# A change to a kernel

A Trainium2 kernel in raw Bass. Each change is traced through the code before it is run; then its result is given, and at the end why.

## The inputs

From the reference program:

~~~python
D_MODEL = 1024
BATCH = 1
SEQ = 512
DEPTH = 1
CHUNK = 64
N_HEADS = D_MODEL // 128
HEAD_DIM = 64
ATT_W = N_HEADS * HEAD_DIM
Q_BLOCK = 128
CONV_C = D_MODEL // 2
CONV_K = 31
PEER_HEADS = 8
PEER_DK = 128
PEER_DHALF = PEER_DK // 2
N_KEYS = 128
N_EXPERTS = N_KEYS * N_KEYS
PEER_TOPK = 16
PEER_BLOCK = 128
ALPHA = (2.0 * DEPTH) ** 0.25
BETA = (8.0 * DEPTH) ** -0.25
LN_EPS = 1e-5
SPLIT_SIZES = (ATT_W, ATT_W, ATT_W, N_HEADS, CONV_C, CONV_C, D_MODEL, D_MODEL)
IN_WIDTH = int(sum(SPLIT_SIZES))
kernel_name = "hybrid_fox_conformer_peer_block"
_drawn_inputs = setup_inputs
def setup_inputs(seed: int = 0) -> dict:
    key = jax.random.key(seed)
    ks = jax.random.split(key, 24)
    f32 = jnp.float32
    nrm = lambda k, shp: jax.random.normal(k, shp, f32)
    L, D = DEPTH, D_MODEL
    return {
        "x": nrm(ks[0], (BATCH, SEQ, D)),
        "c": nrm(ks[1], (BATCH, D)),
        "w_mod": nrm(ks[2], (L, D, 6 * D)) * (0.5 * D ** -0.5),
        "b_mod": nrm(ks[3], (L, 6 * D)) * 0.02,
        "w_in": nrm(ks[4], (L, D, IN_WIDTH)) * D ** -0.5,
        "b_f": jax.random.uniform(ks[5], (L, N_HEADS), f32, 1.0, 5.0),
        "conv_w": nrm(ks[6], (L, CONV_K, CONV_C)) * CONV_K ** -0.5,
        "conv_b": nrm(ks[7], (L, CONV_C)) * 0.02,
        "conv_ln_g": 1.0 + 0.02 * nrm(ks[8], (L, CONV_C)),
        "conv_ln_b": 0.02 * nrm(ks[9], (L, CONV_C)),
        "w_attn_out": nrm(ks[10], (L, ATT_W, D)) * (ATT_W ** -0.5 * BETA),
        "w_conv_out": nrm(ks[11], (L, CONV_C, D)) * (CONV_C ** -0.5 * BETA),
        "w_out": nrm(ks[12], (L, D, D)) * (D ** -0.5 * BETA),
        "ln1_g": 1.0 + 0.02 * nrm(ks[13], (L, D)),
        "ln1_b": 0.02 * nrm(ks[14], (L, D)),
        "peer_wq": nrm(ks[15], (L, D, PEER_HEADS * PEER_DK)) * D ** -0.5,
        "peer_sub_keys": nrm(ks[16], (L, 2, N_KEYS, PEER_DHALF)) * PEER_DHALF ** -0.5,
        "peer_u": nrm(ks[17], (L, N_EXPERTS, D)) * D ** -0.5,
        "peer_v": nrm(ks[18], (L, N_EXPERTS, D)) * BETA,
        "ln2_g": 1.0 + 0.02 * nrm(ks[19], (L, D)),
        "ln2_b": 0.02 * nrm(ks[20], (L, D)),
    }
def setup_inputs(seed=0):
    import zlib
    import numpy as np
    out = dict(_drawn_inputs(seed))
    spreads = {}
    factors = {'conv_b': 3.061, 'conv_ln_g': 3.967, 'conv_ln_b': 4.261, 'ln2_g': 2.835, 'ln2_b': 2.949}
    for name, (base, spread) in spreads.items():
        noise = np.random.default_rng([zlib.crc32(name.encode()), seed]).standard_normal(out[name].shape)
        drawn = base * np.exp(spread * noise) if base else spread * noise
        out[name] = __import__('jax').numpy.asarray(drawn.astype(out[name].dtype))
    for name, factor in factors.items():
        out[name] = (out[name] * factor).astype(out[name].dtype)
    return out
~~~

## The kernel

This version passes the check below. Parts that the changes do not touch are left out, as marked.

~~~python
from contextlib import ExitStack
import concourse.bass as bass
from concourse import mybir
F32 = mybir.dt.float32
F32R = mybir.dt.float32r
I32 = mybir.dt.int32
U32 = mybir.dt.uint32
ALU = mybir.AluOpType
ACT = mybir.ActivationFunctionType
AX = mybir.AxisListType.X
P = 128
D = 1024
T = 512
KD = D // P
TT = T // P
HEADS = 8
DH = 64
AW = HEADS * DH
AT = AW // P
CC = 512
CT = CC // P
TAPS = 31
PH = 8
NK = 128
TOPK = 16
MODT = 6 * D // P
EPS = 1e-5
# ... lines 28 to 34 stand in the diff
STREAM = [("mod", 0), ("mod", 8), ("mod", 1), ("mod", 9), ("w", 0), ("mod", 2), ("w", 1), ("mod", 10), ("w", 2)]
for _m in range(3, 8):
# ... lines 37 to 45 stand in the diff
GR = 8
TD = TT - 1
TN = TD * P
TB = 32
# ... lines 50 to 84 left out
def build(nc, x, cb, b_modc, w_modt, wblk, b_fc, conv_wc, conv_vec, keys_t, u_t, u_tab, v_tab, rows, out):
    with ExitStack() as ctx:
        KB = 1024
        base = (nc.sbuf_base + 31) // 32 * 32
        def sb(name, shape, dt, kb):
            return nc.alloc_sbuf_tensor_at(name, shape, dt, offset=base + int(kb * KB))
        def sem(name):
            return ctx.enter_context(nc.semaphore(name))
        bank = [ctx.enter_context(nc.psum_tensor(f"bank{i}", [P, 512], F32)) for i in range(8)]
        act_hi = sb("act_hi", [P, KD, T], F32R, 0)
        act_lo = sb("act_lo", [P, KD, T], F32R, 16)
        raw = sb("raw", [P, RAW, D], F32, 32)
# ... lines 97 to 101 left out
        prob = sb("prob", [P, 1280], F32, 72)
        probT = sb("probT", [P, TT, T], F32, 77)
        qa = sb("qa", [DH + 2, HEADS, T], F32, 88)
        ka = sb("ka", [DH + 2, HEADS, T], F32, 104)
        att_hi = sb("att_hi", [P, AT, T], F32R, 88)
        att_lo = sb("att_lo", [P, AT, T], F32R, 96)
        cvn_hi = sb("cvn_hi", [P, CT, T], F32R, 104)
        cvn_lo = sb("cvn_lo", [P, CT, T], F32R, 112)
        vals = sb("vals", [P, TT, AW], F32, 120)
        sg = sb("sg", [P, 2, T], F32, 128)
        rows1 = sb("rows1", [P, 3, D], F32, 120)
        hc = sb("hc", [P, CT, T + TAPS - 1], F32, 132)
        conv = sb("conv", [P, CT, T], F32, 141)
        ga = sb("ga", [P, KD, T], F32, 149)
        gb = sb("gb", [P, KD, T], F32, 165)
        xn = sb("xn", [P, TT, D], F32, 149)
        uraw = sb("uraw", [P, KD, T], F32, 165)
# ... lines 119 to 125 stand in the diff
        x2s = sb("x2s", [P, D], F32, 100)
        sc2 = sb("sc2", [P, 2 * PH, NK], F32, 112)
        stage = sb("stage", [P, 2, NK, TB], F32, 120)
        eq = sb("eq", [P, 2, TOPK, NCAND], F32, 192)
# ... lines 130 to 134 left out
        ring = sb("ring", [P, RING, D], F32, 152)
# ... lines 136 to 167 left out
        convw = small("convw", [P, CT, TAPS], F32)
        convv = small("convv", [P, 3, CT], F32)
        bf = small("bf", [HEADS, 1], F32)
# ... lines 171 to 173 left out
        att_s = small("att_s", [P, 4, TT], F32)
# ... lines 175 to 181 left out
        mask = sb("mask", [P, T], F32, 85.5)
# ... lines 183 to 199 left out
        small_in = sem("small_in")
        x_in = [sem(f"x_in{t}") for t in range(TT)]
        c_in = sem("c_in")
        raw_in = [sem(f"raw_in{i}") for i in range(RAW)]
        raw_free = sem("raw_free")
        blk_hi = sem("blk_hi")
        blk_mm = sem("blk_mm")
# ... lines 207 to 209 left out
        const_r = sem("const_r")
# ... lines 211 to 219 left out
        a_lo = sem("a_lo")
        z_act = sem("z_act")
        z_dve = sem("z_dve")
        f_log = sem("f_log")
# ... lines 224 to 230 stand in the diff
        s_mm = sem("s_mm")
        nmax = sem("nmax")
        p_exp = sem("p_exp")
        p_norm = sem("p_norm")
        pT_mm = sem("pT_mm")
        pT_sb = sem("pT_sb")
        o_mm = sem("o_mm")
        o_sb = sem("o_sb")
        scale_r = sem("scale_r")
# ... lines 240 to 246 stand in the diff
        conv_q = sem("conv_q")
        conv_v = sem("conv_v")
        conv_s = sem("conv_s")
        conv_y = sem("conv_y")
# ... lines 251 to 292 left out
        u_in = [sem(f"u_in{i}") for i in range(RAW)]
# ... lines 294 to 311 left out
        class Chain:
            def __init__(self, eng, s):
                self.eng, self.s, self.n = eng, s, 0
            def link(self, ins):
                self.n += 1
                ins.then_inc(self.s, 1)
                self.eng.wait_ge(self.s, self.n)
# ... lines 319 to 331 left out
        Y_BANK = (0, 2, 6, 4)
        def pv_bank(g, half, t):
            if half == 0:
                return bank[2 + t]
# ... lines 336 to 344 stand in the diff
            if last:
                m = last[-1]
                if m in by_dve:
                    pe.wait_ge(z_dve, by_dve.index(m) + 1)
                else:
                    pe.wait_ge(z_act, by_act.index(m) + 1)
        def tri(q):
            return P * q * (q + 1) // 2
# ... lines 353 to 360 left out
        def _(sp):
            sp.dma_start(cs[:], cb.broadcast_to([P, D])).then_inc(c_in, 16)
            for s in range(RAW):
                sp.dma_start(raw[:, s, :], w_modt[STREAM[s][1]]).then_inc(raw_in[s], 16)
                sp.dma_start(xres[:, s, :], x[s * P:(s + 1) * P, :]).then_inc(x_in[s], 16)
            for dst, src in ((bmod[:], b_modc), (bf[:], b_fc), (convw[:], conv_wc), (convv[:], conv_vec)):
                sp.dma_start(dst, src).then_inc(small_in, 16)
            def stream(s):
                kind, n = STREAM[s]
# ... lines 370 to 382 stand in the diff
            for side in range(2):
                sp.dma_start(keys[side * DH:(side + 1) * DH, side * NK:(side + 1) * NK],
                             keys_t[side]).then_inc(small_in, 16)
            def load_u(c):
# ... lines 387 to 399 stand in the diff
            def zero(z):
                per = ZEROS * TB // P
                part = gates_dram[z // per, :, z % per * (NK // per):(z % per + 1) * (NK // per), :]
                sp.dma_start(part.rearrange("p (a i) t -> p a (i t)", a=2),
                             zeros[:].unsqueeze(1).broadcast_to([P, 2, HALF])).then_inc(zero_out, 16)
            for c in range(PRE):
                load_u(c)
                if c == 1:
                    sp.wait_ge(zero_r, 1)
# ... lines 409 to 412 left out
            def load_g(q):
                need(sp, w_mul, 4 * q - 4)
                c = chunk(4 * q)
                sp.dma_start(gring[:, q % 2], gates_dram[:, :, c:c + 4, :].rearrange("b p i t -> p b i t")
                             ).then_inc(g_in[q % 2], 16)
            def load_back(pr):
                m = chunk(2 * pr) // 4
                sp.wait_ge(u_mm, CH)
                sp.wait_ge(w_mul, 2 * pr - 4)
                sp.wait_ge(gel_out[m % 2], 16 * (m // 2 + 1))
                sp.dma_start(gback[:, pr % 3], gel_dram[m, :, 2 * (pr % 2):2 * (pr % 2) + 2, :]
                             ).then_inc(back_in[pr % 3], 16)
            for i in range(2):
                sp.wait_ge(stage_out[i], 16 * (LAID * NBT // 16))
            for k in range(VR):
                load_v(0, k, 0)
            sp.wait_ge(gate_add, 16 * SLOTS)
# ... lines 430 to 452 left out
            for g in range(NG):
                if g == ROW_GROUP:
                    sp.wait_ge(x1_out, 16)
                    sp.dma_start(xfin[:, 0:TD, :], x1_dram[1:TT].rearrange("t p d -> p t d")).then_inc(x1_in, 16)
                    sp.dma_start(xfin[:, TD, :], x1_dram[0]).then_inc(x1_in, 16)
                    for i in range(2):
                        sp.dma_start(rows2[:, 1 + i, :], rows[2 + i:3 + i].broadcast_to([P, D])).then_inc(fin_in, 16)
# ... lines 460 to 464 left out
            for i, t in enumerate((TD, 0, 1)):
                sp.wait_ge(y_p, i + 1)
                r = (t + 1) % TT * P
                sp.dma_start(out[r:r + P, :], xfin[:, t, :]).then_inc(y_out, 16)
            for half in range(2):
                sp.wait_ge(y_r, half + 1)
                cut = slice(half * HALF, (half + 1) * HALF)
                sp.dma_start(out[TD * P:TT * P, cut], xfin[:, TD - 1, cut]).then_inc(y_out, 16)
            sp.wait_ge(y_out, 16 * (TT + 1))
        @block.gpsimd
        def _(pool):
            ch = Chain(pool, pch)
            ch.link(nc.gpsimd.memset(ident[:], 0.0))
            ch.link(nc.gpsimd.affine_select(out=ident[:], in_=ident[:], compare_op=ALU.not_equal, fill=1.0,
# ... lines 479 to 483 left out
            ch.link(nc.gpsimd.memset(hc[:, :, 0:TAPS - 1], 0.0))
            ch.link(nc.gpsimd.memset(qa[DH:DH + 2, :, :], 1.0))
            nc.gpsimd.memset(ka[DH:DH + 2, :, :], 1.0).then_inc(const_r, 1)
# ... lines 487 to 504 stand in the diff
            for i in range(2):
                pool.dma_start(rows1[:, 1 + i, :], rows[i:i + 1].broadcast_to([P, D])).then_inc(row_in, 16)
            pool.wait_ge(blk_mm, O0)
            nc.gpsimd.memset(keys[:], 0.0).then_inc(const_r, 1)
            pool.wait_ge(conv_mm, 2)
            nc.gpsimd.memset(zeros[:], 0.0).then_inc(zero_r, 1)
            def gain_bias(dst, src, rows_of, t):
                ch.link(nc.gpsimd.tensor_tensor(src[:, t, :], src[:, t, :], rows_of[:, 1, :], ALU.mult))
                return nc.gpsimd.tensor_tensor(dst[:, t, :], src[:, t, :], rows_of[:, 2, :], ALU.add)
# ... lines 514 to 528 left out
            def low_u(c):
                pool.wait_ge(u_hi, c + 1)
                nc.gpsimd.tensor_tensor(wlo[:, c % SPL, :], raw[:, c % RAW, :], whi[:, c % SPL, :].bitcast(F32),
                                        ALU.subtract).then_inc(u_lo_pool, 1)
            def scatter(n):
# ... lines 534 to 538 left out
                pool.indirect_dma_start(
                    out=gates_flat, out_offset=bass.IndirectOffsetOnAxis(ap=selS[:, n:n + 1], axis=0),
                    in_=selW[:, n:n + 1], in_offset=None, compute_op=ALU.add).then_inc(gate_add, 16)
# ... lines 542 to 565 left out
            for i, t in enumerate((TD, 0, 1)):
                pool.wait_ge(xa_r, 6 + i + 1)
                nc.gpsimd.tensor_tensor(xfin[:, t, :], acc[:, t, :], rows2[:, 2, :], ALU.add).then_inc(y_p, 1)
        @block.scalar
        def _(act):
            ch = Chain(act, ach)
            def hi(n):
                s = AT_STREAM[("w", n)]
                act.wait_ge(raw_in[s % RAW], 16 * (s // RAW + 1))
                need(act, blk_mm, n - SPL + 1 if n > SPL else 0)
                nc.scalar.activation(w_parts(n)[0][:, :], raw[:, s % RAW, :], ACT.Copy).then_inc(blk_hi, 1)
            def root(done, ts=slice(0, TT)):
                act.wait_ge(var_r, done)
                nc.scalar.activation(sq[:, 1, ts], sq[:, 0, ts], ACT.Sqrt).then_inc(dev_r, 1)
            def modulated(sh, sc, first, biased):
                for kd in range(KD):
                    act.wait_ge(mod_r, biased + (kd if first == 0 else 0) + 1)
                    act.wait_ge(xT_mm, first + kd + 1)
                    nc.scalar.activation(uraw[:, kd, :], bank[kd][:, :], ACT.Identity,
                                         scale=modc[:, sc + kd:sc + kd + 1],
                                         bias=modc[:, sh + kd:sh + kd + 1]).then_inc(u_raw, 1)
                    act.wait_ge(u_raw, first + kd + 1)
                    nc.scalar.activation(act_hi[:, kd, :], uraw[:, kd, :], ACT.Copy).then_inc(a_hi, 1)
            def scaled(dst, src, t):
                return nc.scalar.activation(dst[:, t, :], src[:, t, :], ACT.Identity, scale=sq[:, 2, t:t + 1],
                                            bias=sq[:, 3, t:t + 1])
# ... lines 592 to 598 left out
            hi(1)
            hi(2)
            modulated(0, 8, 0, 0)
            hi(3)
# ... lines 603 to 626 stand in the diff
                    nc.scalar.activation(sg[:, i % 2, :], bank[z_bank[n]][:, :], ACT.Sigmoid).then_inc(z_act, 1)
            def exp_tile(h, q):
# ... lines 629 to 635 stand in the diff
                                     bank[6 + q % 2][:, 0:P * (q + 1)].rearrange("p (k c) -> p k c", c=P),
                                     ACT.Copy).then_inc(pT_sb, 1)
            def head_out(h):
                act.wait_ge(o_mm, h + 1)
                nc.scalar.activation(attT[(h % 2) * DH:(h % 2 + 1) * DH, h // 2, :], bank[3][0:DH, :],
                                     ACT.Copy).then_inc(o_sb, 1)
            def gate_tile(n):
                act.wait_ge(blk_mm, n + 1)
                m = (n - G0) % KD
                nc.scalar.activation((ga if n < G0 + KD else gb)[:, m, :], bank[z_bank[n]][:, :],
                                     ACT.Sigmoid).then_inc(z_act, 1)
# ... lines 647 to 649 left out
            for h in range(HEADS):
                n = G0 + 2 * h
# ... lines 652 to 670 left out
            for i in range(CT):
                act.wait_ge(conv_c, i + 1)
                nc.scalar.activation(hc[:, i, 0:T], conv[:, i, :], ACT.Square).then_inc(conv_q, 1)
# ... lines 674 to 676 left out
            nc.scalar.activation(rbc[:, 2, :], rbc[:, 1, :], ACT.Exp, scale=-0.5).then_inc(conv_s, 1)
            hi(Y0 + 4)
            for i in range(CT):
                act.wait_ge(conv_y, i + 1)
                nc.scalar.activation(conv[:, i, :], conv[:, i, :], ACT.Silu, bias=convv[:, 2, i:i + 1],
                                     scale=convv[:, 1, i:i + 1]).then_inc(conv_a, 1)
                act.wait_ge(conv_a, i + 1)
                nc.scalar.activation(cvn_hi[:, i, :], conv[:, i, :], ACT.Copy).then_inc(part_hi, 1)
# ... lines 685 to 702 left out
            for n in range(W0, NBLK):
                if n + 2 < NBLK:
                    hi(n + 2)
                act.wait_ge(blk_mm, n + 1)
                nc.scalar.activation(qT[:, n - W0, :], bank[(n - W0) % 2][:, :], ACT.Copy).then_inc(z_act, 1)
# ... lines 708 to 712 left out
            def part_u(c):
                act.wait_ge(u_in[c % RAW], 16 * (c // RAW + 1))
                need(act, u_mm, c - SPL + 1)
                nc.scalar.activation(whi[:, c % SPL, :], raw[:, c % RAW, :], ACT.Copy).then_inc(u_hi, 1)
# ... lines 717 to 724 left out
            def ahead(c):
# ... lines 726 to 806 left out
            for i, t in enumerate((TD, 0, 1, 2)):
                if i:
                    root(5 + i, slice(t, t + 1))
                if i < 3:
                    act.wait_ge(scale_r, 5 + i)
                    nc.scalar.activation(acc[:, t, :], acc[:, t, :], ACT.Copy,
                                         scale=sq[:, 2, t:t + 1]).then_inc(xa_r, 1)
        @block.vector
        def _(dve):
            ch = Chain(dve, dch)
            link = ch.link
            done = [0]
            def until(n):
                while done[0] <= AT_STREAM[("w", n)]:
                    entry()
            def entry():
                s = done[0]
                kind, n = STREAM[s]
                dve.wait_ge(raw_in[s % RAW], 16 * (s // RAW + 1))
                if kind == "mod":
                    nc.vector.scalar_tensor_tensor(out=raw[:, s % RAW, :], in0=raw[:, s % RAW, :], scalar=1.0,
                                                   in1=cs[:], op0=ALU.mult, op1=ALU.mult,
                                                   accum_out=modc[:, n:n + 1]).then_inc(raw_free, 1)
                else:
                    dve.wait_ge(blk_hi, n + 1)
                    high, low = w_parts(n)
                    nc.vector.tensor_tensor(low[:, :], raw[:, s % RAW, :], high[:, :].bitcast(F32),
                                            ALU.subtract).then_inc(raw_free, 1)
                done[0] += 1
            def bn(src, t, i):
                return nc.vector.bn_stats(stats[:, t, i, :], src[:, t, i * HALF:(i + 1) * HALF])
            def scales(last, roots, between=lambda: None, shift=True, ts=slice(0, TT), meanwhile=None):
# ... lines 839 to 843 left out
                nc.vector.tensor_scalar(sq[:, 0, ts], mv[:, ts, 1], EPS, None, ALU.add).then_inc(var_r, 1)
# ... lines 845 to 859 left out
            def centred(dst, src, rows_of, t):
                return nc.vector.scalar_tensor_tensor(out=dst[:, t, :], in0=src[:, t, :], scalar=mv[:, t, 0:1],
                                                      in1=rows_of[:, 1, :], op0=ALU.subtract, op1=ALU.mult)
            def finished(dst, src, rows_of, t, cut=slice(0, D)):
                return nc.vector.scalar_tensor_tensor(out=dst[:, t, cut], in0=src[:, t, cut],
                                                      scalar=sq[:, 2, t:t + 1], in1=rows_of[:, 2, cut],
                                                      op0=ALU.mult, op1=ALU.add)
            def low_part(kd, before):
                dve.wait_ge(a_hi, before + kd + 1)
                nc.vector.tensor_tensor(act_lo[:, kd, :], uraw[:, kd, :], act_hi[:, kd, :].bitcast(F32),
                                        ALU.subtract).then_inc(a_lo, 1)
            def bias(m, n, one):
                link(nc.vector.tensor_tensor(modc[:, m:m + n], modc[:, m:m + n], bmod[:, m:m + n], ALU.add))
                if one:
                    link(nc.vector.tensor_scalar(modc[:, m:m + n], modc[:, m:m + n], 1.0, None, ALU.add))
            dve.wait_ge(cs_r, 1)
            for t in range(TT):
                entry()
# ... lines 878 to 880 left out
            scales(last, 1, entry)
            scaled(xn, xres, 0)
            scaled(xn, xres, 1).then_inc(xn_r, 1)
            dve.wait_ge(small_in, 64)
            link(nc.vector.tensor_scalar(bmod[:, 8:16], bmod[:, 8:16], 1.0, None, ALU.add))
            until(2)
            for kd in range(KD + 1):
                if kd < KD:
                    while done[0] <= AT_STREAM[("mod", 8 + kd)]:
                        entry()
                    dve.wait_ge(raw_free, done[0])
                    both = modc[:, kd:kd + 9:8]
# ... lines 893 to 942 stand in the diff
                if k == 0:
                    nc.vector.tensor_scalar(conv[:, i, :], hc[:, i, 0:T], convw[:, i, 0:1], convv[:, 0, i:i + 1],
                                            ALU.mult, ALU.add).then_inc(conv_d, 1)
                else:
                    dve.wait_ge(conv_d, j - DC + 1)
# ... lines 948 to 960 stand in the diff
                score_max(h, 1)
                prob_norm(h, 0)
                prob_norm(h, 1)
# ... lines 964 to 975 stand in the diff
            def diagonals(dst, m0):
                for m in range(KD):
                    last = nc.vector.tensor_scalar(dst[:, m, :], ident[:], modc[:, m0 + m:m0 + m + 1], None, ALU.mult)
                last.then_inc(g_dg, 1)
            att_part(AT - 1)
            until(Y0 + 2)
            def merge(j, g, n):
                dve.wait_ge(blk_mm, n + 1)
                for r in range(2):
# ... lines 985 to 991 stand in the diff
                nc.vector.tensor_tensor(conv[:, i, :], conv[:, i, :], bank[4][:, :], ALU.subtract).then_inc(conv_c, 1)
            merge(0, ga, Y0)
            until(Y0 + 3)
            dve.wait_ge(conv_mm, 2)
            nc.vector.tensor_scalar(rbc[:, 0, :], bank[5][:, :], EPS, None, ALU.add).then_inc(conv_v, 1)
            merge(1, ga, Y0 + 1)
# ... lines 998 to 1000 left out
            link(nc.vector.tensor_scalar(rbc[:, 3, :], rbc[:, 3, :], -0.5, 1.5, ALU.mult, ALU.add))
            link(nc.vector.tensor_tensor(rbc[:, 2, :], rbc[:, 2, :], rbc[:, 3, :], ALU.mult))
            for i in range(CT):
                nc.vector.tensor_tensor(conv[:, i, :], conv[:, i, :], rbc[:, 2, :], ALU.mult).then_inc(conv_y, 1)
            until(Y0 + 4)
            for i in range(CT):
                dve.wait_ge(part_hi, AT + i + 1)
                nc.vector.tensor_tensor(cvn_lo[:, i, :], conv[:, i, :], cvn_hi[:, i, :].bitcast(F32),
                                        ALU.subtract).then_inc(part_lo, 1)
            merge(2, ga, Y0 + 2)
            until(Y0 + 5)
            merge(3, ga, Y0 + 3)
            bias(16, 8, False)
            diagonals(dg1, 16)
            for j in range(4):
                until(Y0 + 6 + j)
                merge(j, gb, Y0 + 4 + j)
                dve.wait_ge(y_free, 4 + j + 1)
                for r in range(2):
                    nc.vector.tensor_tensor(ga[:, 2 * j + r, :], ga[:, 2 * j + r, :], gb[:, 2 * j + r, :],
                                            ALU.add).then_inc(m_raw, 1)
                for r in range(2):
                    m = 2 * j + r
                    dve.wait_ge(a_hi, KD + m + 1)
                    nc.vector.tensor_tensor(act_lo[:, m, :], ga[:, m, :], act_hi[:, m, :].bitcast(F32),
                                            ALU.subtract).then_inc(a_lo, 1)
# ... lines 1027 to 1037 left out
            def gate_bank(t, half):
# ... lines 1039 to 1041 left out
                else:
                    dve.wait_ge(blk_mm, O0 + 4 * half + 4)
                return nc.vector.tensor_tensor(outg[:, t, cut], bank[4 * half + t][:, :], rows1[:, 0, cut], ALU.mult)
            def plus_x(t, half):
                cut = slice(half * HALF, (half + 1) * HALF)
                return nc.vector.scalar_tensor_tensor(out=xres[:, t, cut], in0=xres[:, t, cut], scalar=ALPHA,
                                                      in1=outg[:, t, cut], op0=ALU.mult, op1=ALU.add)
            def gated(half):
                if half == 0:
# ... lines 1051 to 1053 left out
                    until(O0 + 7)
# ... lines 1055 to 1064 left out
                    return last
            for n in range(O0 + 3, O0 + 7):
                until(n)
            gated(0)
# ... lines 1069 to 1075 stand in the diff
            link(centred(outg, xres, rows1, 1))
            finished(xres, outg, rows1, 1).then_inc(x1_r, 1)
            for t in range(2):
                dve.wait_ge(x1_r, t + 1)
# ... lines 1080 to 1085 left out
                bn(xres, t, 0)
                last = bn(xres, t, 1)
            scales(last, 4, ts=slice(2, 4))
            scaled(xn, xres, 2).then_inc(xn_r, 1)
# ... lines 1090 to 1096 stand in the diff
                dve.wait_ge(u_hi, c + 1)
                nc.vector.tensor_tensor(wlo[:, c % SPL, :], raw[:, c % RAW, :],
                                        whi[:, c % SPL, :].bitcast(F32), ALU.subtract).then_inc(u_lo, 1)
            def dot(j):
                dve.wait_ge(ug_in[j % RING], 16 * (j // RING + 1))
                nc.vector.scalar_tensor_tensor(out=ring[:, j % RING, :], in0=ring[:, j % RING, :], scalar=1.0,
                                               in1=x2s[:], op0=ALU.mult, op1=ALU.mult,
                                               accum_out=own_a[:, j:j + 1]).then_inc(dot_r, 1)
            dots = iter(range(SLOTS))
            def best(lists, top, idx, spare, between, free=None):
# ... lines 1107 to 1113 left out
                for o, v, w in zip(top, lists, spare):
                    last = nc.vector.match_replace(w, o[:, 0:8], v, NEG)
                link(last)
                if free is not None:
                    nc.vector.nop().then_inc(free, 1)
# ... lines 1119 to 1129 left out
            def select(s):
# ... lines 1131 to 1172 left out
                nc.vector.tensor_tensor(cv[:], cv[:], gsum[:, 1, :].unsqueeze(2).broadcast_to([P, PH, TOPK]),
                                        ALU.subtract).then_inc(gate_sub, 1)
# ... lines 1175 to 1208 left out
            def transposed(s):
# ... lines 1210 to 1219 left out
                nc.vector.nop().then_inc(selT_sb, 1)
# ... lines 1221 to 1259 left out
            def low_w(g, k):
                dve.wait_ge(w_hi, GR * g + k + 1)
                nc.vector.tensor_tensor(el[:, k, :], wf[:, k % 2, :], eh[:, k, :].bitcast(F32),
                                        ALU.subtract).then_inc(w_lo, 1)
            def low_v(g, n, last=False):
                dve.wait_ge(v_hi, 16 * g + n + 1)
                hi_slot, lo_slot = v_slot(n, last)
                nc.vector.tensor_tensor(lo_slot, vraw[:, n % VR, :], hi_slot.bitcast(F32),
                                        ALU.subtract).then_inc(v_lo, 1)
# ... lines 1269 to 1273 left out
            def add(g, half, first):
                for t in range(TD):
                    wait_sum(g, half, t)
                    need(dve, pv_add, 2 * TD * g + TD * half + t - 2 * TD + 1)
                    dst = acc[:, t, half * HALF:(half + 1) * HALF]
                    src = pv_bank(g, half, t)[:, :]
                    if first:
                        nc.vector.tensor_copy(dst, src).then_inc(pv_add, 1)
                    else:
                        nc.vector.tensor_tensor(dst, dst, src, ALU.add).then_inc(pv_add, 1)
# ... lines 1284 to 1408 left out
        def _(pe):
# ... lines 1410 to 1429 left out
            def low_ready(n):
                pe.wait_ge(raw_free, AT_STREAM[("w", n)] + 1)
            def tile(n, o):
# ... lines 1433 to 1437 left out
                last.then_inc(blk_mm, 1)
            def side_by_side(n, count, before, banks_read):
                low_ready(n)
                pe.wait_ge(u_raw, banks_read)
                for kd in range(KD):
                    pe.wait_ge(a_lo, before + kd + 1)
                    for i in range(count):
# ... lines 1445 to 1450 left out
                        if kd == KD - 1:
                            last.then_inc(blk_mm, 1)
            def rows_block(n, b, o0, blocks=1, tile_done=None):
# ... lines 1454 to 1463 left out
                    if t < TT - 1 and tile_done is not None:
                        last.then_inc(tile_done, 1)
                last.then_inc(blk_mm, blocks)
            pe.wait_ge(const_r, 1)
# ... lines 1468 to 1482 stand in the diff
                   start=True, stop=True).then_inc(s_mm, 1)
            def prob_T(h, q):
                pe.wait_ge(p_norm, 4 * h + q + 1)
                need(pe, pT_sb, 4 * h + q - 1)
                for k in range(q + 1):
                    last = nc.tensor.transpose(bank[6 + q % 2][:, k * P:(k + 1) * P],
                                               prob[:, tri(q) + k * P:tri(q) + (k + 1) * P], ident[:])
                last.then_inc(pT_mm, 1)
            def attend(h):
                pe.wait_ge(pT_sb, 4 * h + 4)
                need(pe, o_sb, h)
                for k in range(TT):
                    last = mm(bank[3][0:DH, k * P:T], vals[:, k, h * DH:(h + 1) * DH], probT[:, k, k * P:T],
# ... lines 1496 to 1502 stand in the diff
                n = G0 + 2 * h
                scores(h, 0)
                scores(h, 1)
# ... lines 1506 to 1508 left out
                tile(n, bank[z_bank[n]][:, :])
# ... lines 1510 to 1514 left out
                tile(n + 1, bank[z_bank[n + 1]][:, :])
                prob_T(h, 2)
                prob_T(h, 3)
            attend(HEADS - 1)
            def branch_block(n, j, src_hi, src_lo, first):
# ... lines 1520 to 1523 left out
                        w = slice((r * AT + k) * P, (r * AT + k + 1) * P)
                        last = three(bank[Y_BANK[j] + r][:, :], whi[:, n % SPL, w], wlo[:, n % SPL, w],
                                     src_hi[:, k, :], src_lo[:, k, :], k == 0, k == AT - 1)
# ... lines 1527 to 1534 stand in the diff
            pe.wait_ge(o_sb, HEADS)
            branch_block(Y0 + 1, 1, att_hi, att_lo, 0)
            for i in range(CT):
                pe.wait_ge(conv_q, i + 1)
                last = mm(bank[5][:, :], consts[:], hc[:, i, 0:T], start=(i == 0), stop=(i == CT - 1))
            last.then_inc(conv_mm, 1)
            branch_block(Y0 + 2, 2, att_hi, att_lo, 0)
            pe.wait_ge(conv_v, 1)
            branch_block(Y0 + 3, 3, att_hi, att_lo, 0)
            for j in range(4):
                pe.wait_ge(y_free, j + 1)
                branch_block(Y0 + 4 + j, j, cvn_hi, cvn_lo, AT)
# ... lines 1547 to 1553 left out
            for half in range(2):
                for b in range(4):
# ... lines 1556 to 1559 left out
                    elif b == 2:
# ... lines 1561 to 1572 left out
            for h in range(2, PH):
                pe.wait_ge(z_act, len(by_act) + h - 1)
                tile(W0 + h, bank[h % 2][:, :])
            pe.wait_ge(small_in, 96)
            pe.wait_ge(z_act, len(by_act) + PH)
# ... lines 1578 to 1695 left out
            for t in range(TD):
                c = slice(t * P, (t + 1) * P)
                pe.wait_ge(pv_add, 2 * TD * (g - 1) + TD + t + 1)
                for k in range(GR):
# ... lines 1700 to 1702 left out
                    ins = three(pv_bank(g, 1, t)[:, :], eh[:, k, c], el[:, k, c], h, l, k == 0, k == GR - 1)
                ins.then_inc(pv_mm, 1)
def kernel(**inputs):
# ... lines 1706 to 1710 left out
    def tiles(w):
        return w.reshape(KD, P, -1, P).transpose(2, 1, 0, 3).reshape(-1, P, D)
    def branch(w):
        return w.reshape(AT, P, 4, 2, P).transpose(2, 1, 3, 0, 4).reshape(4, P, D)
    w_in = a["w_in"][0]
    o = [0, AW, 2 * AW, 3 * AW, 3 * AW + HEADS]
    ca, cbc = o[4], o[4] + CC
    gates = cbc + CC
    wv = w_in[:, o[2]:o[3]].reshape(4, 2, P, AW).transpose(0, 2, 1, 3).reshape(4, P, D)
    pairs = np.stack([tiles(w_in[:, ca:cbc]), tiles(w_in[:, cbc:gates])], 1).reshape(2 * CT, P, D)
# ... lines 1721 to 1727 stand in the diff
        "cb": a["c"],
        "b_modc": a["b_mod"][0].reshape(MODT, P).T,
        "w_modt": a["w_mod"][0].T.reshape(MODT, P, D),
        "wblk": wblk,
        "b_fc": a["b_f"][0][:, None],
        "conv_wc": a["conv_w"][0].reshape(TAPS, CT, P).transpose(2, 1, 0),
        "conv_vec": np.stack([a["conv_b"][0], a["conv_ln_g"][0], a["conv_ln_b"][0]]).reshape(3, CT, P).transpose(2, 0, 1),
# ... lines 1735 to 1742 left out
    for name, arr in arrays.items():
        arr = np.ascontiguousarray(arr)
        feeds[f"in_{name}_dram"] = arr
        args.append(nc.dram_tensor(f"in_{name}_dram", arr.shape, _mybir.dt.from_np(arr.dtype), kind="ExternalInput").ap())
    args.append(nc.dram_tensor("out_0_dram", (T, D), F32, kind="ExternalOutput").ap())
    build(nc, *args)
    r = _run(nc, [feeds], core_ids=[0])
    return r.results[0]["out_0_dram"].reshape(1, T, D)
~~~

## The check

Each version is built for the chip and then run in the instruction-level simulator with its race detector on. The run must end, and the outputs must be finite and agree with the reference within bounds. A version can fail by a data race, a semaphore race, a deadlock, NaN or inf, wrong values, a read of memory that it has not written, or a refusal by the build. The simulator fills memory that was never written with NaN and refuses most reads of bytes that still belong to an earlier tile. The race detector takes semaphore waits and drains, with what follows from them, as order. Queue order serves between TensorE's matmuls and transposes, except in the row-tile case below; on another engine it does not order a compute instruction's write after an earlier compute instruction's read, whatever the distance. It also counts as data races, when nothing orders them, two engines on one PSUM bank and 32-partition quadrant, reads included; two matmuls from different row tiles of one tiling mode into one bank and quadrant; and two Pool instructions in which different Q7 cores both read or both write the same 16 partitions, the cores being counted from each operand's start partition. A wait on an engine's compute instruction covers its earlier compute instructions. Most reads of SBUF or PSUM bytes last written under another tensor's name are refused, padding included.

## Change 1, to the kernel above

~~~diff
--- before.py
+++ after.py
@@ -28,7 +28,7 @@
 ALPHA = 2.0 ** 0.25
 NEG = -3.0e38
 HALF = D // 2
-Q0, K0, F0, V0, C0, G0 = 0, 4, 8, 9, 13, 21
+C0, V0, F0, Q0, K0, G0 = 0, 8, 12, 13, 17, 21
 Y0, O0, W0, NBLK = 37, 45, 53, 61
 RAW = 4
 SPL = 3
@@ -37,9 +37,12 @@
     STREAM += [("mod", _m), ("mod", _m + 8)]
 for _n in range(3, NBLK):
     STREAM.append(("w", _n))
-    if G0 <= _n < G0 + 32:
-        STREAM.append(("mod", _n - G0 + 16))
+    if G0 <= _n < Y0 and (_n - G0) % 2 == 0:
+        STREAM.append(("mod", (_n - G0) // 2 + 16))
+    elif _n >= Y0:
+        STREAM.append(("mod", _n - Y0 + 24))
 AT_STREAM = {e: s for s, e in enumerate(STREAM)}
+TAPS_AHEAD = 5
 RECTS = [(0, 1, 16), (1, 1, 8), (2, 2, 5), (4, 4, 3), (8, 8, 1)]
 NCAND = sum(na * nb for _, na, nb in RECTS)
 CH = NK
@@ -119,7 +122,6 @@
         attT = sb("attT", [P, AT, T], F32, 181)
         frow = sb("frow", [HEADS, 4, T], F32, 189)
         cs = sb("cs", [P, D], F32, 197)
-        ptmp = sb("ptmp", [P, T], F32, 189)
         rbc = sb("rbc", [P, 4, T], F32, 189)
         qT = sb("qT", [P, PH, T], F32, 72)
         gelz = sb("gelz", [P, PS, TN], F32, 88)
@@ -224,7 +226,6 @@
         f_exp = sem("f_exp")
         f_ready = sem("f_ready")
         aug_in = sem("aug_in")
-        v_mm1 = sem("v_mm1")
         v_act = sem("v_act")
         v_dve = sem("v_dve")
         hc_r = sem("hc_r")
@@ -240,7 +241,6 @@
         xa_r = sem("xa_r")
         x1_p = sem("x1_p")
         y_p = sem("y_p")
-        conv_p = sem("conv_p")
         conv_d = sem("conv_d")
         conv_mm = sem("conv_mm")
         conv_c = sem("conv_c")
@@ -336,9 +336,9 @@
             return bank[(5, 6, 7)[t] if g < V_GROUP else (0, 1, 5)[t]]
         def chunk(n):
             return (n + SPILL) % CH
-        TILES = list(range(V0)) + list(range(C0, Y0))
-        z_bank = {n: (n % 3 if n < V0 else (n - C0) % 4 if n < G0 else (n - G0) % 3) for n in TILES}
-        by_dve = [n for n in TILES if n == F0 or (C0 <= n < G0 and (n - C0) % 2 == 0)]
+        TILES = list(range(C0, V0)) + list(range(F0, Y0))
+        z_bank = {n: ((n - C0) % 4 if n < V0 else (n - F0) % 3 if n < G0 else (n - G0) % 3) for n in TILES}
+        by_dve = [n for n in TILES if n == F0 or (n < V0 and (n - C0) % 2 == 0)]
         by_act = [n for n in TILES if n not in by_dve]
         def z_wait(pe, n):
             last = [m for m in TILES if m < n and z_bank[m] == z_bank[n]]
@@ -370,13 +370,13 @@
                 if s >= RAW:
                     sp.wait_ge(raw_free, s - RAW + 1)
                 sp.dma_start(raw[:, s % RAW, :], w_modt[n] if kind == "mod" else wblk[n]).then_inc(raw_in[s % RAW], 16)
-            s_f = AT_STREAM[("w", C0 + 2)]
+            s_f = AT_STREAM[("w", Q0 + 5)]
             for s in range(RAW, s_f):
                 stream(s)
             sp.wait_ge(f_ready, 1)
             for h in range(HEADS):
-                sp.dma_start(qa[DH:DH + 1, h, :], frow[h:h + 1, 0, :]).then_inc(aug_in, 16)
-                sp.dma_start(ka[DH + 1:DH + 2, h, :], frow[h:h + 1, 1, :]).then_inc(aug_in, 16)
+                sp.dma_start(qa[DH:DH + 1, h, :], frow[h:h + 1, 1, :]).then_inc(aug_in, 16)
+                sp.dma_start(ka[DH + 1:DH + 2, h, :], frow[h:h + 1, 0, :]).then_inc(aug_in, 16)
             for s in range(s_f, len(STREAM)):
                 stream(s)
             sp.wait_ge(const_r, 2)
@@ -387,13 +387,14 @@
                 vector, pool_own = low_before(c - RAW + 1)
                 need(sp, u_lo, vector)
                 need(sp, u_lo_pool, pool_own)
+                if c < RAW:
+                    sp.wait_ge(raw_free, len(STREAM) - RAW + c + 1)
                 sp.dma_start(raw[:, c % RAW, :], u_t[c]).then_inc(u_in[c % RAW], 16)
             def load_v(g, k, half):
                 n, c = half * GR + k, chunk(GR * g + k)
                 need(sp, v_lo, 16 * g + n - VR + 1)
                 src = v_half[c, half]
                 sp.dma_start(vraw[:, n % VR, :], src).then_inc(v_in[n % VR], 16)
-            sp.wait_ge(raw_free, len(STREAM))
             def store_gel(m):
                 sp.wait_ge(gel_r, 4 * m + 4)
                 sp.dma_start(gel_dram[m], gelz[:, m % 2 * 4:m % 2 * 4 + 4, :]).then_inc(gel_out[m % 2], 16)
@@ -487,18 +488,8 @@
             pool.wait_ge(const_r, 1)
             pool.wait_ge(xa_r, 2)
             ch.link(nc.gpsimd.memset(mask[:], 0.0))
-            nc.gpsimd.affine_select(out=mask[:], in_=mask[:], compare_op=ALU.is_ge, fill=NEG,
+            nc.gpsimd.affine_select(out=mask[:], in_=mask[:], compare_op=ALU.is_ge, fill=-NEG,
                                     base=T - P, pattern=[[-1, T]], channel_multiplier=1).then_inc(mask_r, 1)
-            i = CT - 1
-            pool.wait_ge(small_in, 64)
-            pool.wait_ge(hc_r, CT)
-            pool.wait_ge(aug_in, 16 * 2 * HEADS)
-            ch.link(nc.gpsimd.tensor_scalar(conv[:, i, :], hc[:, i, 0:T], convw[:, i, 0:1], convv[:, 0, i:i + 1],
-                                            ALU.mult, ALU.add))
-            for k in range(1, TAPS):
-                ch.link(nc.gpsimd.tensor_scalar(ptmp[:], hc[:, i, k:k + T], convw[:, i, k:k + 1], None, ALU.mult))
-                ch.link(nc.gpsimd.tensor_tensor(conv[:, i, :], conv[:, i, :], ptmp[:], ALU.add))
-            pool.nop().then_inc(conv_p, 1)
             pool.wait_ge(o_mm, HEADS)
             for t in range(TT):
                 pool.dma_start(xres[:, t, :], x[t * P:(t + 1) * P, :]).then_inc(x_again, 16)
@@ -603,24 +594,24 @@
             for n in range(G0):
                 if n > 1:
                     hi(n + 2)
-                if n < F0:
+                if n >= Q0:
                     act.wait_ge(blk_mm, n + 1)
                     dst = qa if n < K0 else ka
                     for r in range(2):
-                        ins = nc.scalar.activation(dst[0:DH, 2 * (n % 4) + r, :],
+                        ins = nc.scalar.activation(dst[0:DH, 2 * ((n - Q0) % 4) + r, :],
                                                    bank[z_bank[n]][r * DH:(r + 1) * DH, :], ACT.Copy,
-                                                   scale=DH ** -0.5 if n < K0 else 1.0)
+                                                   scale=-DH ** -0.5 if n < K0 else 1.0)
                     ins.then_inc(z_act, 1)
-                elif n == V0 + 1:
+                if n == Q0:
                     act.wait_ge(f_log, 1)
                     ch.link(nc.scalar.activation(frow[:, 3, :], frow[:, 2, :], ACT.Abs))
                     ch.link(nc.scalar.activation(frow[:, 3, :], frow[:, 3, :], ACT.Exp, scale=-1.0))
                     nc.scalar.activation(frow[:, 3, :], frow[:, 3, :], ACT.Ln, bias=1.0).then_inc(f_exp, 1)
-                elif n == C0 - 1:
-                    act.wait_ge(v_mm1, 1)
+                elif n == F0 - 1:
+                    act.wait_ge(blk_mm, F0)
                     for t in range(2):
                         nc.scalar.activation(vals[:, t, :], bank[4 + t][:, :], ACT.Copy).then_inc(v_act, 1)
-                elif n >= C0 and (n - C0) % 2 == 1:
+                elif n < V0 and (n - C0) % 2 == 1:
                     i = (n - C0) // 2
                     act.wait_ge(blk_mm, n + 1)
                     need(act, hc_r, i - 1)
@@ -629,7 +620,7 @@
                 act.wait_ge(nmax, 4 * h + q + 1)
                 w = P * (q + 1)
                 nc.scalar.activation(prob[:, tri(q):tri(q) + w], bank[4 + q % 2][:, 0:w], ACT.Exp,
-                                     bias=att_s[:, 1, q:q + 1], accum_out=att_s[:, 2, q:q + 1]).then_inc(p_exp, 1)
+                                     scale=-1.0, bias=att_s[:, 1, q:q + 1], accum_out=att_s[:, 2, q:q + 1]).then_inc(p_exp, 1)
             def probs_T(h, q):
                 act.wait_ge(pT_mm, 4 * h + q + 1)
                 nc.scalar.activation(probT[:, 0:q + 1, q * P:(q + 1) * P],
@@ -893,50 +884,7 @@
                     nc.vector.tensor_tensor(both, both, bmod[:, kd:kd + 9:8], ALU.add).then_inc(mod_r, 1)
                 if kd:
                     low_part(kd - 1, 0)
-            until(3)
-            for n in range(G0):
-                if n > 1:
-                    until(n + 2)
-                if n == F0:
-                    dve.wait_ge(blk_mm, n + 1)
-                    nc.vector.tensor_scalar(frow[:, 2, :], bank[z_bank[n]][0:HEADS, :], bf[:, 0:1], None,
-                                            ALU.add).then_inc(f_log, 1)
-                    dve.wait_ge(f_log, 1)
-                    nc.vector.memset(frow[:, 1, :], 1.0).then_inc(z_dve, 1)
-                elif n == V0 + 2:
-                    dve.wait_ge(f_exp, 1)
-                    link(nc.vector.tensor_scalar(frow[:, 2, :], frow[:, 2, :], 0.0, None, ALU.min))
-                    link(nc.vector.tensor_tensor(frow[:, 2, :], frow[:, 2, :], frow[:, 3, :], ALU.subtract))
-                    link(nc.vector.tensor_tensor_scan(frow[:, 0, :], frow[:, 1, :], frow[:, 2, :], 0.0,
-                                                      ALU.mult, ALU.add))
-                    nc.vector.tensor_scalar(frow[:, 1, :], frow[:, 0, :], -1.0, None, ALU.mult).then_inc(f_ready, 1)
-                elif n == C0 - 1:
-                    dve.wait_ge(v_mm1, 1)
-                    for t in range(2, 4):
-                        nc.vector.tensor_copy(vals[:, t, :], bank[4 + t][:, :]).then_inc(v_dve, 1)
-                elif n >= C0 and (n - C0) % 2 == 1:
-                    i = (n - C0) // 2
-                    dve.wait_ge(const_r, 1)
-                    dve.wait_ge(z_act, by_act.index(n) + 1)
-                    nc.vector.tensor_tensor(hc[:, i, TAPS - 1:], bank[z_bank[n - 1]][:, :], sg[:, i % 2, :],
-                                            ALU.mult).then_inc(hc_r, 1)
-                    dve.wait_ge(hc_r, i + 1)
-                    nc.vector.nop().then_inc(z_dve, 1)
-            def score_max(h, q):
-                dve.wait_ge(s_mm, 4 * h + q + 1)
-                w = P * (q + 1)
-                link(nc.vector.tensor_tensor_reduce(out=bank[4 + q % 2][:, 0:w], in0=bank[4 + q % 2][:, 0:w],
-                                                    in1=mask[:, T - w:T], scale=1.0, scalar=NEG,
-                                                    op0=ALU.add, op1=ALU.max, accum_out=att_s[:, 0, q:q + 1]))
-                nc.vector.tensor_scalar(att_s[:, 1, q:q + 1], att_s[:, 0, q:q + 1], -1.0, None,
-                                        ALU.mult).then_inc(nmax, 1)
-            def prob_norm(h, q):
-                dve.wait_ge(p_exp, 4 * h + q + 1)
-                w = P * (q + 1)
-                link(nc.vector.reciprocal(att_s[:, 3, q:q + 1], att_s[:, 2, q:q + 1]))
-                nc.vector.tensor_scalar(prob[:, tri(q):tri(q) + w], prob[:, tri(q):tri(q) + w], att_s[:, 3, q:q + 1],
-                                        None, ALU.mult).then_inc(p_norm, 1)
-            DC = CT - 1
+            DC = CT
             taps = [(k, i) for k in range(TAPS) for i in range(DC)]
             def tap(j):
                 k, i = taps[j]
@@ -948,13 +896,58 @@
                     nc.vector.scalar_tensor_tensor(out=conv[:, i, :], in0=hc[:, i, k:k + T],
                                                    scalar=convw[:, i, k:k + 1], in1=conv[:, i, :],
                                                    op0=ALU.mult, op1=ALU.add).then_inc(conv_d, 1)
+            until(3)
+            for n in range(G0):
+                if n > 1:
+                    until(n + 2)
+                if n == F0:
+                    dve.wait_ge(blk_mm, n + 1)
+                    nc.vector.tensor_scalar(frow[:, 2, :], bank[z_bank[n]][0:HEADS, :], bf[:, 0:1], None,
+                                            ALU.add).then_inc(f_log, 1)
+                    dve.wait_ge(f_log, 1)
+                    nc.vector.memset(frow[:, 1, :], 1.0).then_inc(z_dve, 1)
+                elif n == Q0 + 1:
+                    dve.wait_ge(f_exp, 1)
+                    link(nc.vector.tensor_scalar(frow[:, 2, :], frow[:, 2, :], 0.0, None, ALU.min))
+                    link(nc.vector.tensor_tensor(frow[:, 2, :], frow[:, 2, :], frow[:, 3, :], ALU.subtract))
+                    link(nc.vector.tensor_tensor_scan(frow[:, 0, :], frow[:, 1, :], frow[:, 2, :], 0.0,
+                                                      ALU.mult, ALU.add))
+                    nc.vector.tensor_scalar(frow[:, 1, :], frow[:, 0, :], -1.0, None, ALU.mult).then_inc(f_ready, 1)
+                elif n == F0 - 1:
+                    dve.wait_ge(blk_mm, F0)
+                    for t in range(2, 4):
+                        nc.vector.tensor_copy(vals[:, t, :], bank[4 + t][:, :]).then_inc(v_dve, 1)
+                elif n < V0 and (n - C0) % 2 == 1:
+                    i = (n - C0) // 2
+                    dve.wait_ge(const_r, 1)
+                    dve.wait_ge(z_act, by_act.index(n) + 1)
+                    nc.vector.tensor_tensor(hc[:, i, TAPS - 1:], bank[z_bank[n - 1]][:, :], sg[:, i % 2, :],
+                                            ALU.mult).then_inc(hc_r, 1)
+                    dve.wait_ge(hc_r, i + 1)
+                    nc.vector.nop().then_inc(z_dve, 1)
+                if n >= V0:
+                    dve.wait_ge(hc_r, CT)
+                    for j in range(TAPS_AHEAD * (n - V0), TAPS_AHEAD * (n - V0 + 1)):
+                        tap(j)
+            def score_max(h, q):
+                dve.wait_ge(s_mm, 4 * h + q + 1)
+                w = P * (q + 1)
+                nc.vector.tensor_tensor_reduce(out=bank[4 + q % 2][:, 0:w], in0=bank[4 + q % 2][:, 0:w],
+                                               in1=mask[:, T - w:T], scale=1.0, scalar=-NEG, op0=ALU.add,
+                                               op1=ALU.min, accum_out=att_s[:, 1, q:q + 1]).then_inc(nmax, 1)
+            def prob_norm(h, q):
+                dve.wait_ge(p_exp, 4 * h + q + 1)
+                w = P * (q + 1)
+                link(nc.vector.reciprocal(att_s[:, 3, q:q + 1], att_s[:, 2, q:q + 1]))
+                nc.vector.tensor_scalar(prob[:, tri(q):tri(q) + w], prob[:, tri(q):tri(q) + w], att_s[:, 3, q:q + 1],
+                                        None, ALU.mult).then_inc(p_norm, 1)
             def att_part(i):
                 dve.wait_ge(part_hi, i + 1)
                 nc.vector.tensor_tensor(att_lo[:, i, :], attT[:, i, :], att_hi[:, i, :].bitcast(F32),
                                         ALU.subtract).then_inc(part_lo, 1)
             dve.wait_ge(mask_r, 1)
-            dve.wait_ge(hc_r, CT)
-            share = (len(taps) + 2 * HEADS - 1) // (2 * HEADS)
+            ahead = TAPS_AHEAD * (G0 - V0)
+            share = (len(taps) - ahead + 2 * HEADS - 1) // (2 * HEADS)
             for h in range(HEADS):
                 n = G0 + 2 * h
                 score_max(h, 0)
@@ -964,12 +957,12 @@
                 until(n + 2)
                 score_max(h, 2)
                 score_max(h, 3)
-                for j in range(2 * h * share, min((2 * h + 1) * share, len(taps))):
+                for j in range(ahead + 2 * h * share, min(ahead + (2 * h + 1) * share, len(taps))):
                     tap(j)
                 prob_norm(h, 2)
                 prob_norm(h, 3)
                 until(n + 3)
-                for j in range((2 * h + 1) * share, min((2 * h + 2) * share, len(taps))):
+                for j in range(ahead + (2 * h + 1) * share, min(ahead + (2 * h + 2) * share, len(taps))):
                     tap(j)
                 if h > 4:
                     att_part(h - 5)
@@ -985,7 +978,6 @@
                     last = nc.vector.tensor_tensor(g[:, 2 * j + r, :], g[:, 2 * j + r, :], bank[Y_BANK[j] + r][:, :],
                                                    ALU.mult)
                 last.then_inc(y_free, 1)
-            dve.wait_ge(conv_p, 1)
             dve.wait_ge(conv_d, len(taps))
             dve.wait_ge(conv_mm, 1)
             for i in range(CT):
@@ -1069,7 +1061,6 @@
             until(W0)
             bias(24, 8, False)
             bias(32, 8, True)
-            bias(40, 8, False)
             nc.vector.nop().then_inc(mod_r, 1)
             scales(gated(1), 2, meanwhile=lambda: centred(outg, xres, rows1, 0))
             finished(xres, outg, rows1, 0).then_inc(x1_r, 1)
@@ -1090,7 +1081,9 @@
             until(W0 + 1)
             for kd in range(KD):
                 low_part(kd, 2 * KD)
-            until(NBLK - 1)
+            while done[0] < len(STREAM):
+                entry()
+            bias(40, 8, False)
             def low_u(c):
                 if on_pool(c):
                     return
@@ -1468,15 +1461,13 @@
             transposes(False)
             side_by_side(0, 3, 0, 3)
             for n in range(3, G0):
-                if V0 <= n < C0:
+                if V0 <= n < F0:
                     rows_block(n, n - V0, 4)
-                    if n == C0 - 1:
-                        pe.wait_ge(blk_mm, C0)
-                        pe.nop().then_inc(v_mm1, 1)
                 else:
                     z_wait(pe, n)
                     tile(n, bank[z_bank[n]][:, :])
             def scores(h, q):
+                pe.wait_ge(z_act, by_act.index(K0 + h // 2) + 1)
                 need(pe, p_exp, 4 * h + q - 1)
                 w = P * (q + 1)
                 mm(bank[4 + q % 2][:, 0:w], qa[:, h, q * P:(q + 1) * P], ka[:, h, 0:w],
@@ -1496,7 +1487,6 @@
                               start=(k == 0), stop=(k == TT - 1))
                 last.then_inc(o_mm, 1)
             pe.wait_ge(aug_in, 16 * 2 * HEADS)
-            pe.wait_ge(z_act, 8)
             pe.wait_ge(v_act, 2)
             pe.wait_ge(v_dve, 2)
             for h in range(HEADS):
@@ -1527,8 +1517,7 @@
                 last.then_inc(blk_mm, 1)
             pe.wait_ge(z_act, len(by_act))
             branch_block(Y0, 0, att_hi, att_lo, 0)
-            pe.wait_ge(conv_p, 1)
-            pe.wait_ge(conv_d, (CT - 1) * TAPS)
+            pe.wait_ge(conv_d, CT * TAPS)
             for i in range(CT):
                 last = mm(bank[4][:, :], consts[:], conv[:, i, :], start=(i == 0), stop=(i == CT - 1))
             last.then_inc(conv_mm, 1)
@@ -1721,7 +1710,7 @@
     branches = np.concatenate([branch(a["w_attn_out"][0]), branch(a["w_conv_out"][0])])
     w_out = a["w_out"][0].reshape(4, 2, P, 2, HALF).transpose(3, 0, 2, 1, 4).reshape(8, P, D)
     wblk = np.concatenate([
-        tiles(w_in[:, o[0]:o[1]]), tiles(w_in[:, o[1]:o[2]]), tiles(w_in[:, o[3]:o[3] + P]), wv, pairs,
+        pairs, wv, tiles(w_in[:, o[3]:o[3] + P]), tiles(w_in[:, o[0]:o[1]]), tiles(w_in[:, o[1]:o[2]]),
         tiles(w_in[:, gates:]), branches, w_out, tiles(a["peer_wq"][0])])
     arrays = {
         "x": a["x"][0],
~~~

### Trace

1. Hunks in order.
   - Block order becomes C0=0, V0=8, F0=12, Q0=13, K0=17, G0=21.
   - STREAM places the mod rows differently, and TAPS_AHEAD is added.
   - `ptmp`, `v_mm1` and `conv_p` go.
   - `z_bank` and `by_dve` are remapped.
   - SP: `s_f` moves, the rows of `frow` sent to `qa` and `ka` swap, and the single `raw_free` wait before the u loads becomes a wait per c.
   - Pool: the mask fill flips sign and the Pool convolution goes.
   - ACT: Q scale is negated, the branches are reordered, and exp uses scale -1.
   - DVE: all four conv channels are on DVE, taps start early, `score_max` becomes one instruction, and `bias(40, 8, False)` moves to the end of the stream.
   - PE: V waits, `scores` waits and `conv_d` counts change.
   - The host reorders `wblk`.

2. Are the tiles and banks consistent? `z_bank` gives n=0..7 banks 0,1,2,3,0,1,2,3. n=12..20 take 0,1,2 in rotation, and so does G. `by_dve`=[0,2,4,6,12], `by_act`=[1,3,5,7,13..20,21..36]. Tile 3 is the first tile in bank 3. The transposes' bank 3 was read by ACT before `a_hi`, and `side_by_side` waits on `a_lo` up to 8, so that read is covered. Tile 4 waits `z_dve` 1, tile 12 waits `z_dve` 3 (tile 4), and tile 15 waits `z_dve` 5 (F0). The increments come in that order, so the map holds.

3. First trips on ACT and DVE. ACT n=1 waits `blk_mm` 2, writes `sg[0]` and makes `z_act` 1. DVE n=1 waits 1, writes hc 0, and its nop makes `z_dve` 1. At i=2 ACT needs `hc_r` 1 before it reuses `sg[0]`. No cycle is seen.

4. V and F. At n=11 both engines wait `blk_mm` F0=12, which the fourth V block supplies. DVE n=12 gives `f_log`, ACT n=13 gives `f_exp`, and DVE n=14 gives `f_ready` after `until(16)`. SP has loaded through w17 before it waits `f_ready`, so this does not deadlock.

5. Signs. The score becomes -(s q·k) - Fq + Fk, since `qa` gets row 1 (-F) and `ka` row 0 (+F). The mask adds +3e38, and the min is the negated maximum, used as bias. exp(-z + min) is the old softmax argument, and 3e38 plus a score stays finite. `att_s[:, 1, q]` is rewritten only after `s_mm`, which implies the previous head's `p_exp`. The arithmetic is unchanged.

6. Taps. There are 124. n=8..20 runs 65, share = (59+15)//16 = 4, and the loops run 65..68, 69..72, ..., 121..123. Tap j waits `conv_d` j-3, which covers tap j-4 on the same channel. PE waits 124. Every tap runs exactly once.

7. Do the removed Pool waits matter to rows1 at 120..132 KiB, which lies over `vals` and `sg`? Pool still waits `o_mm` 8. PE reached that through `p_norm` waits, and these cover DVE's earlier reads of `sg`. Closed by `pe.wait_ge(p_norm, 4 * h + q + 1)`.

8. Length of STREAM. The initial list has 9 entries and _m=3..7 adds 10, making 19. w3..w60 adds 58. Mods 16..23 follow n=21,23,..,35 (8 entries), and mods 24..47 follow n=37..60 (24 entries). The total is 109. The last entries are s=105 mod 45 or a neighbour, s=107 w60 and s=108 mod 47. Slots are s % 4: 105 in slot 1, 106 in slot 2, 107 in slot 3, 108 in slot 0. Writing out the tail gives w59=105, mod 46=106, w60=107, mod 47=108, which corrects the loose label for s=105.

9. Does the new load wait protect those slots? The lines are `sp.wait_ge(raw_free, len(STREAM) - RAW + c + 1)` for c < RAW, then `sp.dma_start(raw[:, c % RAW, :], u_t[c])`. For c=0 the wait is 106, so entries 0..105 are consumed, and the destination is slot 0. The last stream tenant of slot 0 is s=108, consumed only at `raw_free` 109. The formula would suit a length divisible by 4, but 109 % 4 = 1.
   - c=1 waits 107 and slot 1 needs 106, so it is fine.
   - c=2 waits 108 and slot 2 needs 107, so it is fine.
   - c=3 waits 109 and slot 3 needs 108, so it is fine.
   - Only c=0 is short.

   `need(sp, u_lo, vector)` with c - RAW + 1 negative concerns u chunks only; `low_before` is left out, but it counts u work and not `raw_free`.

10. Follow c=0. SP issued stream(108) into slot 0 after `raw_free` 105, then waits 106 and issues u_t[0] into the same 4 KiB per partition. The stream(108) DMA signals `raw_in[0]`, which SP does not await. The Trainium skill's DMA page (DMA: Bandwidth & Descriptors) says two DMAs through one engine or queue are not ordered in completion. So write against write is unordered, and so is the u write against DVE's read and in-place write of slot 0 for mod 47. That is a data race on any schedule, because no semaphore links them.

11. The moved bias. `while done[0] < len(STREAM): entry()` ends with mod 47, whose `accum_out` is `modc[:, 47:48]`. The next DVE instruction is the tensor_tensor of `bias(40, 8, False)`, reading and writing modc[:, 40:48]. No wait lies between them; `link` waits only afterwards. In the kd loop `dve.wait_ge(raw_free, done[0])` stands before such a read. The VectorE page of the Trainium skill says the pipeline drain does not make a same-engine read after write safe. This is a second unordered pair. In the old place w53's entry and two linked biases stood between.

12. The other biases. Mods 24..39 precede w53. DVE's `blk_mm` waits on O blocks follow PE's `low_ready`, which covers 24..31, and the link inside `bias(24, ...)` covers 32..39. Both are ordered. Readers of modc 40..47 are in left-out lines and cannot be judged.

13. Weighing. The attention sign change, banks and taps hold. Two places lack order: raw slot 0 between stream 108 and u chunk 0, and modc columns 46 and 47. Neither depends on timing, since the happens-before edge is absent. Wrong values could follow from slot 0, but the detector would be expected to report the race first.

Verdict before the run: it fails with a data race (chance of passing: 3 in 100).

### Result

The version failed with a data race.

~~~text
RaceCondition: Single-core race (core 0)
WRITE(raw_51) without proper synchronization with prior op WRITE(raw_51) that updates raw_in0 to 448, but this WRITE only waited on raw_in0 >= 432. Both are SDMA packets (numbered per (queue, engine) ring, over the whole run, in the order their producers registered them): prior is packets on HWDGE queue of SP (qSPDynamicHW) engines 0,1,2,3,4,5,6,7,8,9,10,11,12,13,14,15 (#133 on engine 0); current is packets on HWDGE queue of SP (qSPDynamicHW) engines 0,1,2,3,4,5,6,7,8,9,10,11,12,13,14,15 (#136 on engine 0): same ring (engine 0), but no packet from #133 up to (not including) #136 carries DMB or [cut]
Prior Instruction I-386 :  SP DMACopy wait:S[raw_free]>=105 out=[dt.float32@raw_51_set:[[4096, 128], [1, 1024]]] in=[dt.float32@in_w_modt_dram_set+6160384:[[1024, 128], [1, 1024]]] queue=qSPDynamicHW mode=Copy oob_is_err=True cce_op=AluOpType.bypass single_packet=False ant_dge_precooked=True  update:S[raw_in0]+=16
Current Instruction I-391 :  SP DMACopy wait:S[raw_free]>=106 out=[dt.float32@raw_51_set:[[4096, 128], [1, 1024]]] in=[dt.float32@in_u_t_dram_set:[[1024, 128], [1, 1024]]] queue=qSPDynamicHW mode=Copy oob_is_err=True cce_op=AluOpType.bypass single_packet=False ant_dge_precooked=True  update:S[u_in0]+=16
~~~

## Trying a fix

Steps 8 to 10 found it: I-386 is stream(108), mod 47, carrying `raw_in0` to 448; I-391 is `u_t[0]`, waiting only for `raw_free` 106. Each slot must await its own last tenant. Step 11's unordered `modc` column 47 is mended as well. The message's end is cut.

~~~diff
--- before.py
+++ after.py
@@ -389,5 +389,5 @@
                 need(sp, u_lo_pool, pool_own)
                 if c < RAW:
-                    sp.wait_ge(raw_free, len(STREAM) - RAW + c + 1)
+                    sp.wait_ge(raw_free, len(STREAM) - (len(STREAM) - 1 - c) % RAW)
                 sp.dma_start(raw[:, c % RAW, :], u_t[c]).then_inc(u_in[c % RAW], 16)
             def load_v(g, k, half):
@@ -1084,4 +1084,5 @@
             while done[0] < len(STREAM):
                 entry()
+            dve.wait_ge(raw_free, done[0])
             bias(40, 8, False)
             def low_u(c):
~~~

For c=0..3 the counts become 109, 106, 107 and 108, one past each slot's last entry. Entry 108 itself awaits its load, so `u_t[0]` follows both. The DVE wait orders mod 47's `accum_out` and its read of `cs` before later work. Neither wait needs a u load by the printed lines, so no cycle is seen. Left-out readers of `modc` 40..47 and reused memory remain the risk. Chance of passing: 80 in 100.

The patched version passed the check.

The run confirms both edits together and shows no further fault; nothing was run on a chip. No run tested the added DVE wait alone, so no run shows its need; the rule in step 11 asks for it. The patch cures the race. It gives up the intended early u loads: SP issues `u_t[0]` first and now waits for 109, so 106, 107 and 108 for c=1..3 add nothing. Issuing the loads of slots 1 to 3 first would let them wait only for 106 to 108; that was not run.

## Why change 1 failed

The deciding rule stands in the message and in the Trainium skill's DMA page: the same ring does not order two DMAs' writes. Before the change, the single `sp.wait_ge(raw_free, len(STREAM))` stood ahead of every u load and covered all four slots. The split formula fits only a length divisible by `RAW`.

A chip is exposed too (not run): the mod row, or DVE's in-place product, can land over u chunk 0, or mod 47 can be computed from u data.

The trace in hindsight. The forecast of a data race was right, and steps 8 to 10 decided it. Step 8's "s=105 mod 45 or a neighbour" was corrected within the step to w59. The result confirms step 10's write against write; the DVE accesses to slot 0 follow from the same missing edge but are not named. Step 11's missing wait is not shown by any run; the patched version adds that wait. Step 9's `c - RAW + 1` is zero, not negative, for c=3, which does not touch its finding on c=0. Step 9 leaned on the left-out `low_before`, and step 12 partly on left-out lines of `gate_bank`. Readers of `modc` 40..47 stay unseen.

To carry over. When one final wait on a ring buffer is split into a wait per slot, compute each slot's last tenant from the actual stream length modulo the ring size. When a consumer is moved directly behind an accumulator's producer on VectorE, look for a semaphore wait between them.
